# A change to a kernel

A Trainium2 kernel in raw Bass. Each change is traced through the code before it is run; then its result is given, and at the end why.

## The inputs

From the reference program:

~~~python
D_MODEL = 1024
BATCH = 1
SEQ = 128
DEPTH = 2
DEC_BATCH = 1
DEC_SEQ = 512
PAST_LEN = 128
GRID_W = 64
F_GROUPS = 4
F_GROUP_DIM = 64
F_WIDTH = F_GROUPS * F_GROUP_DIM
MLA_HEADS = 8
QK_NOPE = 64
QK_ROPE = 32
V_DIM = 64
Q_LORA = 256
KV_LORA = 128
MLA_WIDTH = MLA_HEADS * V_DIM
GLA_HEADS = 4
GLA_DK = 32
GLA_DV = 64
GLA_WIDTH = GLA_HEADS * GLA_DV
GLA_GATE_RANK = 16
GLA_TAU = 16.0
GLA_CHUNK = 64
D_FF = 4 * D_MODEL
N_BRANCH = 3
ROPE_BASE = 10000.0
NORM_EPS = 1e-6
Q_BLOCK = 128
IN_SIZES = (F_WIDTH, Q_LORA, KV_LORA, QK_ROPE, GLA_HEADS * GLA_DK, GLA_HEADS * GLA_DK,
            GLA_WIDTH, GLA_WIDTH, GLA_GATE_RANK, GLA_GATE_RANK, N_BRANCH * D_MODEL)
D_IN = F_WIDTH + Q_LORA + KV_LORA + QK_ROPE + 2 * GLA_HEADS * GLA_DK + 2 * GLA_WIDTH + 2 * GLA_GATE_RANK + N_BRANCH * D_MODEL
kernel_name = 'hybrid_fourier_mla_gla_prefix_dit_step'
~~~

The reference program's inputs, by name, type and shape:

~~~text
x_prompt: float32 [1, 128, 1024]
x_sample: float32 [1, 512, 1024]
c: float32 [1, 1024]
cache_mla_ckv: float32 [1, 2, 128, 128]
cache_mla_krope: float32 [1, 2, 128, 32]
state_gla: float32 [1, 2, 2, 4, 32, 64]
c_ctx: float32 [1024]
w_mod: float32 [2, 1024, 6144]
b_mod: float32 [2, 6144]
norm1_g: float32 [2, 1024]
w_in: float32 [2, 1024, 4544]
mla_q_norm_g: float32 [2, 256]
mla_kv_norm_g: float32 [2, 128]
w_q_up: float32 [2, 256, 768]
w_kv_up: float32 [2, 128, 1024]
gla_wa2_f: float32 [2, 16, 128]
gla_ba_f: float32 [2, 128]
gla_wa2_b: float32 [2, 16, 128]
gla_ba_b: float32 [2, 128]
gla_norm_g: float32 [2, 256]
w_o_fourier: float32 [2, 256, 1024]
w_o_mla: float32 [2, 512, 1024]
w_o_gla: float32 [2, 256, 1024]
w_out: float32 [2, 1024, 1024]
norm2_g: float32 [2, 1024]
w_ff1: float32 [2, 1024, 4096]
w_ff2: float32 [2, 4096, 1024]
final_norm_g: float32 [1024]
~~~

## The kernel

This version passes the check below. Parts that the changes do not touch are left out, as marked.

~~~python
from contextlib import ExitStack
import numpy as np
import concourse.bass as bass
from concourse import mybir
ALU = mybir.AluOpType
ACT = mybir.ActivationFunctionType
AX = mybir.AxisListType
F32 = mybir.dt.float32
F32R = mybir.dt.float32r
U8 = mybir.dt.uint8
P = 128
D = 1024
KT = D // P
# ... lines 14 to 41 left out
OUT0 = MIX0 + 3 * KT
FF0 = OUT0 + KT
# ... lines 44 to 50 left out
PAIRS = FRONT_TILES + 5 * KT + OUT_TILES + FF_BLOCKS * 2 * KT
# ... lines 52 to 55 left out
G_PREP = sum(GATE_GLUE)
G_LEVELS = G_PREP + sum(GATE_BLOCK) + sum(GATE_PREP)
GATE_LAST = 7
G_LAST = 2 * KT * KT - GATE_LAST
assert G_LEVELS + 8 * GATE_LEVEL == 2 * KT * KT
UNITS = 6 * DEPTH
UNIT_PAIRS = KT // 2
MOD_PAIRS = UNITS * UNIT_PAIRS
START_PAIRS = 2 * UNIT_PAIRS
FIRST_PAIRS = START_PAIRS
def mods_after(s):
# ... lines 67 to 76 stand in the diff
    return 0
MOD_FROM = [START_PAIRS + sum(mods_after(t) for t in range(s)) for s in range(MAIN + 1)]
assert MOD_FROM[MAIN] == MOD_PAIRS
def stream_order():
    order = [("main", 0), ("main", 1)]
    for s in range(MAIN):
        if s + 2 < MAIN:
            order.append(("main", s + 2))
        order += [("mod", n) for n in range(2 * MOD_FROM[s], 2 * MOD_FROM[s + 1])]
    return order
ORDER = stream_order()
# ... lines 88 to 93 left out
def by_sevens(s):
    i = s % PER
    if MIX0 <= i < OUT0:
        m, q = divmod(i - MIX0, 3)
        return m >= 1 and q < 2
    f, q = divmod(i - FF0, 2 * KT)
    return f >= 0 and q in (range(4, KT) if f == 0 else range(KT))
def leads(s):
    i = s % PER
    return by_sevens(s) and ((i - MIX0) % 3 == 0 if i < OUT0 else (i - FF0) % 2 == 0)
def in_mix(s):
    return MIX0 <= s % PER < OUT0
# ... lines 106 to 120 left out
def whole_product(o):
# ... lines 122 to 124 left out
    return o < O_FF or not by_sevens(FF0 + o - O_FF)
# ... lines 126 to 130 left out
def product_of(s, half):
# ... lines 132 to 134 left out
    elif i < OUT0:
        m, q = divmod(i - MIX0, 3)
        n = done(O_MIX + 5 * m + (q if q < 2 else 3 + half))
    else:
        n = done(O_OUT + (i - OUT0))
# ... lines 140 to 152 left out
V_BMOD = 0
# ... lines 154 to 157 left out
V_BA = V_KVG + 1
# ... lines 159 to 201 left out
    def at(self, sem, n, layer=None):
        per, start = self.per_layer[id(sem)]
        return (self.layer if layer is None else layer) * per + n + start
# ... lines 205 to 208 left out
def build(nc, xT, cond, first, stream, small, vecs, table, dft, mask, yT, ckvT_out, krT_out, st_out, x_kept):
    per_layer = {}
    at = [-(-nc.sbuf_base // 32) * 32]
# ... lines 212 to 215 left out
    with ExitStack() as ctx:
# ... lines 217 to 221 left out
        uh = sb("hid_hi_parts", [P, KT, TOK], F32R)
        ul = sb("hid_lo_parts", [P, KT, TOK], F32R)
        diff_lo_ff = nc.alloc_sbuf_tensor_at("diff_lo_parts", [P, KT, TOK], F32R, offset=at[0])
        M = sb("merged", [P, KT, TOK])
# ... lines 226 to 237 left out
        modv = sb("modulation", [P, 6 * KT, 2])
# ... lines 239 to 248 left out
        gqk = sb("gla_q_k", [P, 2, TOK])
# ... lines 250 to 262 left out
        pair_free = [sem(f"pair_free{j}", PAIRS // 2) for j in range(2)]
# ... lines 264 to 277 left out
        h_ready = sem("h_ready", 4 * KT)
# ... lines 279 to 345 left out
        hid_sq = sem("hid_sq", 32)
        hid_hi = sem("hid_hi", 32)
        hid_ready = sem("hid_ready", 32)
# ... lines 349 to 357 left out
        h_full = sem("h_full", 2)
        diff_sum = sem("diff_sum", 8)
# ... lines 360 to 407 left out
        OT = gqk
# ... lines 409 to 411 left out
        R, tmp, hid = gqk[:, 0, :], gqk[:, 1, :], gr
        s1_sb = (lat[:, 0:4 * P].rearrange("p (k n) -> p k n", k=4),
                 gqk[:, 0, 0:4 * P].rearrange("p (k n) -> p k n", k=4))
# ... lines 415 to 432 left out
        def half_cols(h):
            return slice(h * HALF, (h + 1) * HALF)
        def half_groups(h):
            return ((0, slice(0, CTX)), (1, slice(CTX, HALF))) if h == 0 else ((1, slice(HALF, TOK)),)
# ... lines 437 to 440 left out
        def quarter(t, r, c):
            return t[:, 4 * r:4 * r + 4, half_cols(c)]
# ... lines 443 to 470 left out
        def block_bank(s, n):
            odd = not in_mix(s) and s % PER % 4 != FF0 % 4
# ... lines 473 to 488 left out
        def _(sp):
# ... lines 490 to 502 left out
            for n in range(KT):
                ks, cols = slice(n % 4 * 2, n % 4 * 2 + 2), half_cols(HALVES[n // 4])
# ... lines 505 to 508 left out
        def _(pool):
# ... lines 510 to 515 left out
            def block_sums(s):
                s1, b = s1_sb[in_mix(s)], BLOCK[s]
                a11, a12, a21, a22 = raw_half(s, 0), raw_half(s, 1), raw_half(s + 1, 0), raw_half(s + 1, 1)
                for t in (s, s + 1):
                    r = PLACE["main", t]
                    pool.wait_ge(raw_in[r % RAW], 16 * (r // RAW + 1))
                if b > 0:
                    pool.wait_ge(block_lo, b - SEVEN + 3)
                nc.gpsimd.tensor_tensor(s1, a21, a22, ALU.add).then_inc(block_sum, 1)
                pool.wait_ge(block_sum, 4 * b // SEVEN + 1)
                nc.gpsimd.tensor_tensor(a21, a11, a21, ALU.subtract).then_inc(block_sum, 1)
                pool.wait_ge(block_lo, b + 1)
                pool.wait_ge(block_sum, 4 * b // SEVEN + 2)
                nc.gpsimd.tensor_tensor(a11, s1, a11, ALU.subtract).then_inc(block_sum, 1)
# ... lines 530 to 535 stand in the diff
                    pool.dma_start(cst[:, C_ID:C_N], table[:, C_ID:C_N]).then_inc(table_in, 16)
                    pool.dma_start(mask_f, mask).then_inc(mask_in, 16)
                    pool.dma_start(sm[:, :], small[0]).then_inc(small_in, 16)
                else:
                    pool.wait_ge(mm_done, e.at(mm_done, 0))
                pool.dma_start(U[:, U_DFT:U_NEG + P], dft).then_inc(dft_in, 16)
                pool.wait_ge(lora_ready, e.at(lora_ready, 1))
                pool.dma_start(ckvT_out[e.layer], ckvT[:, 0:CTX]).then_inc(ckv_out, 16)
                pool.dma_start(krT_out[e.layer], misc[0:32, 0:CTX]).then_inc(ckv_out, 16)
                pool.wait_ge(states_ready, e.at(states_ready, 1))
                pool.dma_start(st_out[e.layer], states[:, :, 0, :]).then_inc(state_out, 16)
                pool.wait_ge(og_mm, e.at(og_mm, 1))
                src = xT if e.layer == 0 else x_kept
                pool.wait_ge(gate_scratch_free, e.at(gate_scratch_free, 1))
                for m in range(1, KT):
                    block_sums(e.layer * PER + MIX0 + 3 * m)
                    pool.wait_ge(gate_used, e.at(gate_used, m + 1))
# ... lines 553 to 558 stand in the diff
                if e.layer + 1 < DEPTH:
                    pool.wait_ge(mm_done, e.at(mm_done, done(O_FF + 2 * KT * (FF_BLOCKS - 1) + KT)))
                    pool.dma_start(sm[:, :], small[e.layer + 1]).then_inc(small_in, 16)
                    for k in range(KT):
                        pool.wait_ge(pair_free[k % 2], e.at(pair_free[k % 2], (PAIRS - KT + k) // 2 + 1))
                        pool.dma_start(x_kept[:, k, :], x[:, k, :]).then_inc(x_out[k], 16)
            pool.wait_ge(ckv_out, DEPTH * 32)
            pool.wait_ge(state_out, DEPTH * 16)
        @block.tensor
        def _(pe):
            e = Engine(pe, per_layer)
# ... lines 570 to 579 left out
            def banks_read(o):
                pe.wait_ge(pair_free[o % 2], e.at(pair_free[o % 2], o // 2))
# ... lines 582 to 584 left out
            def half_step(o, s, k, h, hi, lo):
                for n, (w, a) in enumerate(((wh, hi), (wh, lo), (wl, hi))):
                    last = mm(pair(o)[:, h, :], weight(w, s, k), a[:, k, half_cols(h)],
# ... lines 588 to 590 left out
            def half_mean_square(h, n, squared):
                pe.wait_ge(sums, e.at(sums, n))
                mm(ps[:, 4 + h, 0:HALF], tab(C_ONE), M[:, 0, half_cols(h)], start=True, stop=False)
                pe.wait_ge(half_squared, e.at(half_squared, squared))
                mm(ps[:, 4 + h, 0:HALF], tab(C_ONE), M[:, KT - 1, half_cols(h)],
                   start=False, stop=True).then_inc(meansq, 1)
            def last_two(b, o, i, hi, lo):
                for p, h in enumerate(HALVES):
                    for j in range(2):
# ... lines 600 to 606 left out
                        if p == 1:
                            modulation(i + j)
            def first_two(o, i, n, behind):
                for p, h in enumerate(HALVES):
                    lag = NORM_LAG[p]
                    for k in range(KT + lag):
                        if k < KT:
                            pe.wait_ge(h_ready, e.at(h_ready, 2 * KT * n + KT * p + k + 1))
# ... lines 615 to 625 left out
            def first_step(o, i, k, h, p):
                s = e.layer * PER + i
                for n, (w, a) in enumerate(((wh, hh), (wh, hl), (wl, hh))):
                    last = mm(pair(o)[:, h, :], weight(w, s, k), a[:, k, half_cols(h)],
# ... lines 630 to 669 left out
            def modulation(i):
                s = e.layer * PER + i
                for u in unit_ends(s - 2):
                    turn_unit(u)
                for n in range(MOD_FROM[s], MOD_FROM[s + 1]):
                    mod_pair(n)
            def mean_square():
                pe.wait_ge(sums, 1)
                for h in range(2):
                    mm(ps[:, 4 + h, 0:HALF], tab(C_ONE), M[:, 0, half_cols(h)], start=True, stop=False)
                pe.wait_ge(x_squared, KT)
                for h in range(2):
                    last = mm(ps[:, 4 + h, 0:HALF], tab(C_ONE), M[:, KT - 1, half_cols(h)], start=False, stop=True)
                last.then_inc(meansq, 1)
            def pair_by_sevens(o, i, free):
                s = e.layer * PER + i
                mix, b = in_mix(s), BLOCK[s]
                for n in range(SEVEN):
                    pe.wait_ge(block_lo, b + n + 1)
                    if n in free:
                        used = free[n]
                        pe.wait_ge(pair_free[used % 2], e.at(pair_free[used % 2], used // 2 + 1))
# ... lines 692 to 706 left out
                modulation(i)
                modulation(i + 1)
# ... lines 709 to 737 left out
            for e.layer in range(DEPTH):
                first_two(0, 0, 0, e.layer > 0)
                modulation(0)
                modulation(1)
                for q in range(2, FRONT_TILES):
# ... lines 743 to 745 left out
                    modulation(q)
# ... lines 747 to 780 left out
                for a in range(2):
                    pe.wait_ge(pair_free[a], e.at(pair_free[a], FRONT_TILES // 2))
# ... lines 783 to 977 left out
                for m in range(KT):
# ... lines 979 to 981 left out
                    for q in range(2 if m == 0 else 0):
# ... lines 983 to 986 left out
                        modulation(i + q)
# ... lines 988 to 990 left out
                    for b, ks in enumerate((range(0, 2), range(2, 6), range(6, 8))):
                        used = (o - 1, o + 1, o + 2)[b]
                        if m > 0 or b > 0:
                            pe.wait_ge(pair_free[used % 2], e.at(pair_free[used % 2], used // 2 + 1))
                        product(branch_banks(b), i + 2, uh, ul, ks)
                    modulation(i + 2)
                two_products(O_OUT, OUT0, hh, hl, m_ready, 0, MIX_LAG)
                modulation(OUT0)
                modulation(OUT0 + 1)
                for q in range(2, OUT_TILES - 2):
                    tile_ready(OUT0 + q)
                    banks_read(O_OUT + q)
                    product(pair(O_OUT + q), OUT0 + q, hh, hl)
                    modulation(OUT0 + q)
                last_two(0, O_OUT + OUT_TILES - 2, OUT0 + OUT_TILES - 2, hh, hl)
                for f in range(FF_BLOCKS):
                    i, o = FF0 + 2 * KT * f, O_FF + 2 * KT * f
                    for q in range(4 if f == 0 else 0):
# ... lines 1009 to 1014 left out
                        modulation(i + q)
# ... lines 1016 to 1019 left out
                    for q in range(KT if f < FF_BLOCKS - 1 else KT - 2):
                        tile_ready(i + KT + q)
                        banks_read(o + KT + q)
                        for k in range(KT):
                            if q == 0:
                                pe.wait_ge(hid_ready, e.at(hid_ready, KT * f + k + 1))
                            k_step(pair(o + KT + q), e.layer * PER + i + KT + q, k, uh, ul, k == 0, k == KT - 1)
                        modulation(i + KT + q)
                last_two(1, PAIRS - 2, PER - 2, uh, ul)
            half_mean_square(HALVES[1], 4, 8)
        @block.scalar
        def _(act):
            e = Engine(act, per_layer, act_step)
            fn = nc.scalar.activation
# ... lines 1034 to 1056 left out
            def hid_by_sevens(f, q, o):
                act.wait_ge(pair_free[q % 2], e.at(pair_free[q % 2], (o + q) // 2 + 1))
                e.link(fn(gqk[:, q % 2, :], gqk[:, q % 2, :], ACT.Relu))
                act.wait_ge(hid_ready, e.at(hid_ready, KT * f + q - 1))
                fn(hid[:, q % 2, :], gqk[:, q % 2, :], ACT.Square).then_inc(hid_sq, 1)
                act.wait_ge(hid_sq, e.at(hid_sq, KT * f + q + 1))
                copy(uh[:, q, :], hid[:, q % 2, :]).then_inc(hid_hi, 1)
# ... lines 1064 to 1066 left out
                    if n == 4:
                        act.wait_ge(p57_sb, BLOCK[s] // SEVEN + 1)
                    ready = (p1_sb, p5_sb, u2_sb)[n // 2]
                    copy(copies(s)[n // 2], ps[:, block_bank(s, n), 0:HALF]).then_inc(ready, 1)
                cast_entry(RING[s] + n + 4)
            def pair_by_sevens(f, q, o, first):
                for n in range(SEVEN):
                    pair_step(e.layer * PER + FF0 + 2 * KT * f + q, n)
                    if n == 1 and not first:
                        hid_by_sevens(f, q - 1, o)
                hid_by_sevens(f, q, o)
# ... lines 1078 to 1092 stand in the diff
                    act.wait_ge(mod_turned, u)
                copy(mrow(u), ps[:, unit_bank(u), :]).then_inc(mod_row, 1)
            def modulation(i):
                for u in unit_ends(e.layer * PER + i - 1):
                    unit_row(u)
            def square(k):
                fn(M[:, k, :], x[:, k, :], ACT.Square).then_inc(x_squared, 1)
            def rsqrt(dst, src, link):
                link(fn(dst, src, ACT.Ln, bias=eps))
                return fn(dst, dst, ACT.Exp, scale=-0.5)
            def norm_factor():
                act.wait_ge(meansq, 1)
                rsqrt(halves(R), ps[:, 4:6, 0:HALF], e.link).then_inc(rstd, 1)
            def half_norm_factor(h, n, layer):
                act.wait_ge(meansq, e.at(meansq, n, layer))
                rsqrt(R[:, half_cols(h)], ps[:, 4 + h, 0:HALF], e.link).then_inc(rstd, 1)
            def half_square(k, h):
                cols = half_cols(h)
                fn(M[:, k, cols], x[:, k, cols], ACT.Square).then_inc(half_squared, 1)
            def last_two(b, i):
# ... lines 1113 to 1118 left out
                act.wait_ge(pair_free[0], e.at(pair_free[0], (O_OUT + OUT_TILES) // 2 if b == 0 else PAIRS // 2))
                half_square(KT - 2, HALVES[1])
                split_next(i)
                modulation(i)
            def last_square(b):
                act.wait_ge(pair_free[1], e.at(pair_free[1], (O_OUT + OUT_TILES) // 2 if b == 0 else PAIRS // 2))
                half_square(KT - 1, HALVES[1])
            def norm_part(n, p, k):
                cols = half_cols(HALVES[p])
                for g, gcols in half_groups(HALVES[p]):
                    shift = modv[:, 3 * n * KT + k, g:g + 1]
                    if by_scale(p, k):
                        ins = fn(M[:, k, gcols], M[:, k, gcols], ACT.Identity, bias=shift, scale=aff[:, n, k, g:g + 1])
                    else:
                        ins = fn(hh[:, k, gcols], M[:, k, gcols], ACT.Identity, bias=shift)
# ... lines 1134 to 1137 left out
            def norm(n, layer, b, i):
                act.wait_ge(mod_read, 6 * layer + (2 if n == 0 else 5))
                for p in range(2):
                    for k in range(KT):
                        act.wait_ge(xhat, e.at(xhat, 2 * KT * n + KT * p + k + 1, layer))
                        norm_part(n, p, k)
                        if p == 0 and k == 2:
                            split_next(i)
                            modulation(i)
# ... lines 1147 to 1162 left out
            fn(csf[:, :, :], cnd[:, :, :], ACT.Sigmoid).then_inc(cond_sig, 1)
# ... lines 1164 to 1176 left out
            for e.layer in range(DEPTH):
                for q in range(FRONT_TILES):
                    act.wait_ge(mm_done, e.at(mm_done, q + 1))
                    split_next(q)
                    dst = (cq[:, 0, :], cq[:, 1, :], ckvT[:, 0:TOK], misc, zfT[:, 0, :], zfT[:, 1, :], gvT[:, 0, :],
                           gvT[:, 1, :], gqk[:, 0, :], gqk[:, 1, :], gr[:, 0, :], gr[:, 1, :])[q]
                    scale = float(G_DK) ** -0.5 if q == 8 else 1.0
                    ins = fn(halves(dst), pair(q), ACT.Copy, scale=scale)
                    ins.then_inc(pair_free[q % 2], 1)
                    modulation(q)
                    if q == 2:
                        act.wait_ge(pair_free[0], e.at(pair_free[0], 2))
                        act.wait_ge(pair_free[1], e.at(pair_free[1], 1))
                        fn(M[:, 0:2, :], cq, ACT.Square, scale=2.0)
                        fn(M[:, 5, :], ckvT[:, 0:TOK], ACT.Square).then_inc(lora_sq, 1)
                    if q == 4:
                        act.wait_ge(lora_ms, e.at(lora_ms, 1))
                        for a in range(2):
                            fn(halves(M[:, 6 + a, :]), ps[:, 4 + 2 * a:6 + 2 * a, 0:HALF], ACT.Ln, bias=eps)
                        e.link(fn(M[:, 5, 0:1], M[:, 5, 0:1], ACT.Copy))
                        fn(M[:, 6:8, :], M[:, 6:8, :], ACT.Exp, scale=-0.5).then_inc(lora_rstd, 1)
                    if q == 6:
                        act.wait_ge(lora_ready, e.at(lora_ready, 1))
                        act.wait_ge(la_mm, e.at(la_mm, 1))
                        for d in range(2):
                            fn(halves(la_e[d]), ps[:, 4 + 2 * d:6 + 2 * d, 0:HALF], ACT.Abs, bias=vl(e.layer, V_BA + d))
                            fn(halves(la_u[d]), ps[:, 4 + 2 * d:6 + 2 * d, 0:HALF], ACT.Identity,
                               bias=vl(e.layer, V_BA + d)).then_inc(la_u_ready, 1)
                        act.wait_ge(la_u_ready, e.at(la_u_ready, 2))
                        for d in range(2):
                            ins = fn(la_e[d], la_e[d], ACT.Exp, scale=-1.0)
                        e.link(ins)
                        for d in range(2):
                            fn(la_e[d], la_e[d], ACT.Ln, bias=1.0).then_inc(la_log, 1)
                    if q >= 10:
                        act.wait_ge(pair_free[q % 2], e.at(pair_free[q % 2], q // 2 + 1))
                        fn(M[:, q - 10, :], gr[:, q - 10, :], ACT.Sigmoid).then_inc(r_sig, 1)
# ... lines 1214 to 1238 left out
                def exponent(n):
# ... lines 1240 to 1246 left out
                    fn(dst, src, ACT.Exp, bias=stat[:, 0, n % 4:n % 4 + 1],
# ... lines 1248 to 1276 left out
                for u in range(BLOCKS + 1):
# ... lines 1278 to 1286 left out
                    if u == 15:
                        act.wait_ge(gd_diff, e.at(gd_diff, 1))
                        fn(KD[:, 0, :], KD[:, 0, :], ACT.Exp, scale=1 / TAU)
                    if u == 16:
                        fn(KD[:, 1, :].rearrange("p (c n) -> p c n", c=NCH), FB[:, 1, :, 0:CH], ACT.Exp,
                           scale=1 / TAU).then_inc(gd_exp, 1)
                def decays(lv):
                    act.wait_ge(e_diff, e.at(e_diff, lv + 1))
                    fn(E[:, lv % 2, :, :], E[:, lv % 2, :, :], ACT.Exp, scale=1 / TAU).then_inc(e_exp, 1)
# ... lines 1296 to 1300 left out
                fn(QD[:, 0, :].rearrange("p (c n) -> p c n", c=NCH), FB[:, 0, :, 1:CH + 1], ACT.Exp, scale=1 / TAU)
                fn(QD[:, 1, :], QD[:, 1, :], ACT.Exp, scale=1 / TAU)
                fn(gdec[:, :, :], FB[:, :, :, CH], ACT.Exp, scale=1 / TAU).then_inc(gd_exp, 1)
# ... lines 1304 to 1315 left out
                for k in range(6):
                    copy(uh[:, k, :], M[:, k, :]).then_inc(cat_hi, 1)
                act.wait_ge(state_out, e.at(state_out, 16))
                act.wait_ge(og_mm, e.at(og_mm, 1))
                for f_, dst in ((ACT.Copy, OT), (ACT.Square, OSQ)):
                    for t in range(2):
                        fn(dst[:, t, CTX:TOK], ps[:, t, :], f_)
                    ins = fn(dst[:, :, 0:CTX], ps[:, 2, 0:2 * CTX].rearrange("p (t n) -> p t n", t=2), f_)
# ... lines 1324 to 1327 left out
                for k in range(6, KT):
                    act.wait_ge(og_cat, e.at(og_cat, k - 5))
                    copy(uh[:, k, :], M[:, k, :]).then_inc(cat_hi, 1)
                for m in range(KT):
# ... lines 1332 to 1335 left out
                    fn(G[:, 0, :], x[:, m, :], ACT.Sigmoid).then_inc(gate_used, 1)
                    for q in range(2 if m == 0 else 0):
                        act.wait_ge(mm_done, e.at(mm_done, done(o + q)))
                        fn(halves(G[:, 1 + q, :]), pair(o + q), ACT.Sigmoid).then_inc(pair_free[(o + q) % 2], 1)
                        split_next(i + q)
                        modulation(i + q)
                        for n in range(2 * q, 2 * q + 2):
                            cast_diff(True, n)
                    if m > 0:
                        for n in range(SEVEN):
                            pair_step(e.layer * PER + i, n)
                        for q in range(2):
                            act.wait_ge(pair_free[(o + q) % 2], e.at(pair_free[(o + q) % 2], (o + q) // 2 + 1))
                            fn(G[:, 1 + q, :], G[:, 1 + q, :], ACT.Sigmoid).then_inc(mix_sig, 1)
                            modulation(i + q)
# ... lines 1351 to 1354 left out
                    modulation(i + 2)
# ... lines 1356 to 1358 left out
                for q in range(OUT_TILES - 2):
                    split_next(OUT0 + q)
                    modulation(OUT0 + q)
                    act.wait_ge(pair_free[q % 2], e.at(pair_free[q % 2], (O_OUT + q) // 2 + 1))
                    square(q)
                last_two(0, OUT0 + OUT_TILES - 2)
                norm(1, e.layer, 0, OUT0 + OUT_TILES - 1)
                for f in range(FF_BLOCKS):
                    if f == 1:
                        act.preload_act_table_set(LN)
                    i, o = FF0 + 2 * KT * f, O_FF + 2 * KT * f
                    for q in range(4 if f == 0 else 0):
# ... lines 1371 to 1387 stand in the diff
                        modulation(i + q + 1)
                    hid_by_sevens(f, KT - 1, o)
                    for q in range(KT if f < FF_BLOCKS - 1 else KT - 2):
                        split_next(i + KT + q)
                        modulation(i + KT + q)
                        if f == FF_BLOCKS - 1:
                            act.wait_ge(pair_free[q % 2], e.at(pair_free[q % 2], (o + KT + q) // 2 + 1))
                            square(q)
                last_two(1, PER - 2)
                if e.layer + 1 < DEPTH:
                    norm(0, e.layer + 1, 1, PER - 1)
# ... lines 1399 to 1401 left out
        def _(dve):
            e = Engine(dve, per_layer, dve_step)
            v = nc.vector
            tt, ts, stt, cp = v.tensor_tensor, v.tensor_scalar, v.scalar_tensor_tensor, v.tensor_copy
            def low(dst, full, hi):
                return tt(dst, full, hi.bitcast(F32), ALU.subtract)
            def low_entry(r):
# ... lines 1409 to 1411 left out
                if whole:
                    dve.wait_ge(w_hi, 2 * PLAIN[s] - 1 + n)
                    ins = low(place(wl, r), raw_half(s, n), place(wh, r))
# ... lines 1415 to 1418 left out
                low(place(wl, r), block_source(s, n), place(wh, r)).then_inc(block_lo, 1)
# ... lines 1420 to 1422 left out
            def hid_low(f, q):
                dve.wait_ge(hid_hi, e.at(hid_hi, KT * f + q + 1))
                low(ul[:, q, :], hid[:, q % 2, :], uh[:, q, :]).then_inc(hid_ready, 1)
            def pair_step(s, o, n, tiles):
# ... lines 1427 to 1431 left out
                if n == 1:
                    dve.wait_ge(p1_sb, no)
                    tt(tiles[0][:, half_cols(0)], bank, p1, ALU.add)
                if n == 3:
                    dve.wait_ge(p5_sb, no)
                    tt(p57, bank, p5, ALU.add).then_inc(p57_sb, 1)
                if n == 5:
                    tt(tiles[0][:, half_cols(1)], bank, u2, ALU.add).then_inc(pair_free[o % 2], 1)
                if n == 6:
                    tt(tiles[1][:, half_cols(0)], bank, u2, ALU.add).then_inc(pair_free[(o + 1) % 2], 1)
                low_entry(RING[s] + n + 4)
                if n == 4:
                    dve.wait_ge(u2_sb, no)
                    dve.wait_ge(p57_sb, no)
                    tt(tiles[1][:, half_cols(1)], p57, u2, ALU.add)
            def pair_by_sevens(f, q, o, first):
                for n in range(SEVEN):
                    if n == 1:
                        dve.wait_ge(hid_sq, e.at(hid_sq, KT * f + q - 1))
                    if n == 4:
                        dve.wait_ge(hid_sq, e.at(hid_sq, KT * f + q))
                    pair_step(e.layer * PER + FF0 + 2 * KT * f + q, o + q, n, (gqk[:, 0, :], gqk[:, 1, :]))
                    if f == 0 and first and n == 1:
                        low_diff(False, 3)
                    if n == 0 and not first:
                        hid_low(f, q - 2)
                    if n == 2 and not first:
# ... lines 1459 to 1465 stand in the diff
                base = 0 if mix else 4
                if n == 2:
                    dve.wait_ge(diff_sum, e.at(diff_sum, base + 1))
                if n == 3:
                    dve.wait_ge(diff_sum, e.at(diff_sum, base + 3))
                dst, a, b = ((b11, b12, b11), (b12, b22, b12), (b22, b22, b11), (b21, b21, b22))[n]
                tt(dst, a, b, ALU.subtract).then_inc(diff_sum, 1)
            def low_diff(mix, n):
                dve.wait_ge(diff_cast, e.at(diff_cast, (0 if mix else 4) + n + 1))
                low(diff_lo(mix, n), diff(mix, n), diff_hi(mix, n)).then_inc(diff_ready, 1)
            def unit_read(u):
# ... lines 1477 to 1481 left out
                bias = vl(l, V_BMOD + part * KT, KT).rearrange("p (c j) -> p c j", c=2).unsqueeze(3)
                ins = tt(modv[:, cols, :].rearrange("p (c j) a -> p c j a", c=2),
                         ps[:, unit_bank(u), 0:16].rearrange("p (j c a) -> p c j a", j=4, c=2),
                         bias.to_broadcast([P, 2, 4, 2]), ALU.add)
                if part in (1, 4):
# ... lines 1487 to 1489 left out
                    ins = stt(aff[:, n, :, :], modv[:, cols, :], 1.0, gain, ALU.add, ALU.mult)
                ins.then_inc(mod_read, 1)
            def modulation(i):
                for u in unit_ends(e.layer * PER + i - 3):
                    unit_read(u)
            def add_square(k):
                dve.wait_ge(x_squared, e.at(x_squared, square_of[0] + k + 1))
                ins = tt(M[:, 0, :], M[:, 0, :], M[:, k, :], ALU.add)
# ... lines 1498 to 1502 left out
            def add_half(k, o, gate, h):
                for g, src, cols in groups(o):
                    if (cols.start >= HALF) == (h == 1):
                        ins = stt(x[:, k, cols], src, modv[:, gate * KT + k, g:g + 1], x[:, k, cols], ALU.mult, ALU.add)
                return ins
            def half_sum(b, p):
                cols = half_cols(HALVES[p])
                dve.wait_ge(half_squared, e.at(half_squared, 4 * b + 2 * p + 1))
                tt(M[:, 0, cols], M[:, 0, cols], M[:, KT - 2, cols], ALU.add).then_inc(sums, 1)
            def last_two(b, o, gate):
# ... lines 1513 to 1519 left out
                add_half(KT - 2, o, gate, HALVES[1]).then_inc(pair_free[0], 1)
            def last_add(o, gate):
                dve.wait_ge(mm_done, e.at(mm_done, done(o)))
                add_half(KT - 1, o, gate, HALVES[1]).then_inc(pair_free[1], 1)
            def hat(n, p, k):
                if by_scale(p, k):
                    cols = half_cols(HALVES[p])
                    return tt(M[:, k, cols], x[:, k, cols], R[:, cols], ALU.mult)
                for g, cols in half_groups(HALVES[p]):
                    ins = stt(M[:, k, cols], x[:, k, cols], aff[:, n, k, g:g + 1], R[:, cols], ALU.mult, ALU.mult)
                return ins
            def norm_low(n, layer, p, k):
                dve.wait_ge(h_hi, e.at(h_hi, 2 * KT * n + KT * p + k + 1, layer))
                if by_scale(p, k):
                    cols = half_cols(HALVES[p])
                    ins = low(hl[:, k, cols], M[:, k, cols], hh[:, k, cols])
                else:
                    for g, cols in half_groups(HALVES[p]):
                        ins = stt(hl[:, k, cols], M[:, k, cols], modv[:, 3 * n * KT + k, g:g + 1],
                                  hh[:, k, cols].bitcast(F32), ALU.add, ALU.subtract)
                ins.then_inc(h_ready, 1)
            def norm(n, layer, b, o, i, gate, ahead=2):
                dve.wait_ge(mod_read, 6 * layer + (2 if n == 0 else 5))
                for p in range(2):
                    dve.wait_ge(rstd, e.at(rstd, 2 * b + p + 1))
                    for k in range(KT + ahead):
# ... lines 1546 to 1551 left out
                        if p == 0 and k == 2:
                            split_next(i)
                            modulation(i)
                        if p == 0 and k == 3:
                            last_add(o + 1, gate)
                        if p == 0 and k == KT - 1:
                            split_next(i + 1)
                            modulation(i + 1)
# ... lines 1560 to 1567 left out
            def mix_low(k):
                dve.wait_ge(m_hi, e.at(m_hi, k + 1))
                low(hl[:, k, :], M[:, k, :], hh[:, k, :]).then_inc(m_ready, 1)
            def add_to_x(k, o, gate):
                for g, src, cols in groups(o):
                    ins = stt(x[:, k, cols], src, modv[:, gate * KT + k, g:g + 1], x[:, k, cols], ALU.mult, ALU.add)
# ... lines 1574 to 1579 left out
            tt(cs[:, :, 0:2], csf[:, :, :], cnd[:, :, :], ALU.mult).then_inc(cond_ready, 1)
# ... lines 1581 to 1590 left out
            for e.layer in range(DEPTH):
                for q in range(FRONT_TILES):
                    split_next(q)
                    modulation(q)
# ... lines 1595 to 1597 left out
                    if q == 4:
                        dve.wait_ge(lora_rstd, e.at(lora_rstd, 1))
                        e.link(ts(M[:, 6, :], M[:, 6, :], ATT_SCALE, None, ALU.mult))
                        for t in range(2):
                            stt(cq[:, t, :], cq[:, t, :], vl(e.layer, V_QG + t), M[:, 6, :], ALU.mult, ALU.mult)
                        stt(ckvT[:, 0:TOK], ckvT[:, 0:TOK], vl(e.layer, V_KVG), M[:, 7, :], ALU.mult, ALU.mult).then_inc(lora_ready, 1)
                    if q == 7:
# ... lines 1605 to 1608 left out
                        for d in range(2):
                            for c in range(NCH):
                                ins = v.tensor_tensor_scan(FB[:, d, c, 1:CH + 1], la_u[d][:, c * CH:(c + 1) * CH],
                                                           zero.to_broadcast([P, CH]), 0.0, ALU.add, ALU.min)
# ... lines 1613 to 1625 left out
                for t in range(2):
                    dve.wait_ge(r_sig, e.at(r_sig, t + 1))
                    tt(gr[:, t, :], gr[:, t, :], M[:, t, :], ALU.mult)
                dve.wait_ge(dft_mm, e.at(dft_mm, 4))
                tt(rt[0:32, 0, :], misc[0:32, CTX:TOK], tab(C_COS, LAT, slice(0, 32)), ALU.mult)
                e.link(tt(rt[0:32, 1, :], misc[64:96, CTX:TOK], tab(C_COS, LAT, slice(64, 96)), ALU.mult))
# ... lines 1632 to 1635 left out
                for g in range(4):
                    ins = tt(kr[32 * g:32 * g + 32, CTX:TOK], rt[0:32, 0, :], rt[0:32, 1, :], ALU.add)
# ... lines 1638 to 1649 left out
                def rope(p):
# ... lines 1651 to 1653 left out
                    tt(rt[0:64, 0, :], ps[0:64, bank, :], tab(C_COS, LAT, slice(0, 64)), ALU.mult)
                    e.link(tt(rt[0:64, 1, :], ps[64:128, bank, :], tab(C_COS, LAT, slice(64, 128)), ALU.mult))
                    for g in range(2):
                        ins = tt(qr[b][64 * g:64 * g + 64, CTX:TOK], rt[0:64, 0, :], rt[0:64, 1, :], ALU.add)
# ... lines 1658 to 1663 left out
                def normalise(n):
# ... lines 1665 to 1667 left out
                    ts(p, p, stat[:, 2, n % 4:n % 4 + 1], None, ALU.mult).then_inc(p_ready, 1)
# ... lines 1669 to 1678 left out
                def decay_difference(d, dst, lo_):
                    tt(dst.rearrange("p (c n) -> p c n", c=NCH), FB[:, d, :, CH:CH + 1].to_broadcast([P, NCH, CH]),
                       FB[:, d, :, lo_:lo_ + CH], ALU.subtract).then_inc(gd_diff, 1)
                dve.wait_ge(ckv_out, e.at(ckv_out, 32))
                for u in range(BLOCKS + 2):
# ... lines 1684 to 1697 left out
                    if u in (17, 18):
                        dve.wait_ge(gd_exp, e.at(gd_exp, 1))
                        d = u - 17
                        ins = tt(KD[:, d, :], KD[:, d, :], gqk[:, 1, :], ALU.mult)
                        if d == 1:
                            ins.then_inc(gd_ready, 1)
                def differences(lv):
# ... lines 1705 to 1707 left out
                    tt(level(E[:, b], 0, s, 1), prefix(0, s, 1, 1), middle(0, s), ALU.subtract)
                    tt(level(E[:, b], 0, s, 0), middle(1, s), prefix(1, s, 0, 0), ALU.subtract)
                    tt(level(E[:, b], 1, s, 0), middle(0, s), prefix(0, s, 0, 1), ALU.subtract)
                    tt(level(E[:, b], 1, s, 1), prefix(1, s, 1, 0), middle(1, s), ALU.subtract).then_inc(e_diff, 1)
# ... lines 1712 to 1719 left out
                tt(QKl[:, 0, :, :], E[:, 0, :, :], gqk[:, :, :], ALU.mult).then_inc(level_ready, 1)
                gate_splits(G_PREP, G_LEVELS)
                own = tab(C_BM, 256)
                for d in range(2):
                    dve.wait_ge(u_mm, e.at(u_mm, d + 1))
                    for j in range(4):
                        slot = j if d == 0 or j == 0 else 4 - j
                        u = ps[:, U_BANK[2 * d + j // 2], (j % 2) * 256:(j % 2 + 1) * 256]
                        ins = tt(states[:, d, slot, :], u, own, ALU.mult)
# ... lines 1729 to 1731 left out
                for slot in (1, 2, 3):
                    for d in range(2):
                        c = slot if d == 0 else 5 - slot
                        old = states[:, d, slot - 1, :] if slot > 1 else sm[:, SM_ST + d * 256:SM_ST + (d + 1) * 256]
                        ins = stt(states[:, d, slot, :], old, gdec[:, d, c:c + 1], states[:, d, slot, :],
                                  ALU.mult, ALU.add)
# ... lines 1738 to 1740 left out
                tt(QD, QD, gqk[:, 0:1, :].to_broadcast([P, 2, TOK]), ALU.mult)
                for lv in range(1, 9):
                    if lv < 6:
                        differences(lv + 1)
                    if lv < 8:
                        if lv >= 2:
                            dve.wait_ge(score_mm, e.at(score_mm, lv - 1))
                        if lv < 7:
                            dve.wait_ge(e_exp, e.at(e_exp, lv + 1))
                            ins = tt(QKl[:, lv % 2, :, :], E[:, lv % 2, :, :], gqk[:, :, :], ALU.mult)
                        else:
                            ins = stt(QKl[:, lv % 2, 0, :], gqk[:, 0, :], 2.0 * D, gqk[:, 1, :], ALU.mult, ALU.mult)
                        ins.then_inc(level_ready, 1)
                    if lv >= 2:
                        dve.wait_ge(score_mm, e.at(score_mm, lv))
                        if lv == 2:
                            dve.wait_ge(first_sb, e.at(first_sb, 1))
                        for h in range(G_HEADS):
                            v.copy_predicated(Ts[:, h, CTX:TOK].rearrange("p (c n) -> p c n", n=CH),
                                              msk[:, lv - 1:lv, :].to_broadcast([P, 4, CH]),
                                              ps[:, h, :].rearrange("p (c n) -> p c n", n=CH))
                        for h in range(2):
                            ins = v.copy_predicated(Ts[:, h::2, 0:CTX], msk[:, lv - 1:lv, :].to_broadcast([P, 2, CH]),
# ... lines 1764 to 1774 stand in the diff
                    tt(M[:, 6 + t, :], M[:, 6 + t, :], gr[:, t, :], ALU.mult).then_inc(og_cat, 1)
                for k in range(6, KT):
                    dve.wait_ge(cat_hi, e.at(cat_hi, k + 1))
                    ins = low(ul[:, k, :], M[:, k, :], uh[:, k, :])
# ... lines 1779 to 1793 stand in the diff
                        modulation(i)
                        modulation(i + 1)
                    out = halves(M[:, m, :])
                    for b in range(3):
                        if b == 0:
                            dve.wait_ge(gate_used, e.at(gate_used, m + 1))
                            for g in (o, o + 1) if m == KT - 1 else ():
                                dve.wait_ge(pair_free[g % 2], e.at(pair_free[g % 2], g // 2 + 1))
                        elif m == 0:
                            g = o + b - 1
                            dve.wait_ge(pair_free[g % 2], e.at(pair_free[g % 2], g // 2 + 1))
                        else:
                            dve.wait_ge(mix_sig, e.at(mix_sig, 2 * (m - 1) + b))
                        r = o + 2 + b
                        dve.wait_ge(mm_done, e.at(mm_done, done(r)))
                        dst = out if b == 0 else halves(tmp)
                        tt(dst, branch_banks(b), halves(G[:, b, :]), ALU.mult).then_inc(pair_free[r % 2], 1)
                        if b > 0:
                            low_entry(RING[e.layer * PER + i + 2] + 3 + b)
                        dve.wait_ge(pair_free[r % 2], e.at(pair_free[r % 2], r // 2 + 1))
                        if b == 1:
                            e.link(tt(out, out, halves(tmp), ALU.add))
# ... lines 1816 to 1822 stand in the diff
                                mix_low(k)
                    modulation(i + 2)
                for k in range(4, KT):
                    mix_low(k)
                square_of[0] = 0
                dve.wait_ge(mod_read, 6 * e.layer + 3)
                for q in range(OUT_TILES):
                    dve.wait_ge(x_back[q], e.at(x_back[q], 16))
                for q in range(OUT_TILES - 2):
                    dve.wait_ge(mm_done, e.at(mm_done, done(O_OUT + q)))
                    add_to_x(q, q, 2).then_inc(pair_free[q % 2], 1)
                    if q >= 2:
                        add_square(q - 1)
                    split_next(OUT0 + q)
                    modulation(OUT0 + q)
                last_two(0, O_OUT + OUT_TILES - 2, 2)
                norm(1, e.layer, 0, O_OUT + OUT_TILES - 2, OUT0 + OUT_TILES - 2, 2)
                dve.wait_ge(mod_read, 6 * e.layer + 5)
                square_of[0] = KT - 2
                for f in range(FF_BLOCKS):
# ... lines 1843 to 1863 stand in the diff
                        modulation(i + q)
                        modulation(i + q + 1)
                    for q in range(KT - 2, KT):
                        hid_low(f, q)
                    for q in range(KT if f < FF_BLOCKS - 1 else KT - 2):
                        if f == 0 and q == 0:
                            dve.wait_ge(mod_read, 6 * e.layer + 6)
                        dve.wait_ge(mm_done, e.at(mm_done, done(o + KT + q)))
                        add_to_x(q, q, 5).then_inc(pair_free[q % 2], 1)
                        if f == FF_BLOCKS - 1 and q >= 2:
                            add_square(q - 1)
                        split_next(i + KT + q)
                        modulation(i + KT + q)
# ... lines 1877 to 1880 left out
            for p, h in enumerate(HALVES):
                dve.wait_ge(rstd, e.at(rstd, 3 + p))
                for k in range(KT):
# ... lines 1884 to 1886 left out
                    cols = half_cols(h)
                    stt(M[:, k, cols], x[:, k, cols], g, R[:, cols], ALU.mult, ALU.mult).then_inc(fin_y, 1)
# ... lines 1889 to 1993 left out
~~~

## The check

Each version is built for the chip and then run in the instruction-level simulator with its race detector on. The run must end, and the outputs must be finite and agree with the reference within bounds. A version can fail by a data race, a semaphore race, a deadlock, NaN or inf, wrong values, a read of memory that it has not written, or a refusal by the build. The simulator fills memory that was never written with NaN and refuses most reads of bytes that still belong to an earlier tile. The race detector takes semaphore waits and drains, with what follows from them, as order. Queue order serves between TensorE's matmuls and transposes, except in the row-tile case below; on another engine it does not order a compute instruction's write after an earlier compute instruction's read, whatever the distance. It also counts as data races, when nothing orders them, two engines on one PSUM bank and 32-partition quadrant, reads included; two matmuls from different row tiles of one tiling mode into one bank and quadrant; and two Pool instructions in which different Q7 cores both read or both write the same 16 partitions, the cores being counted from each operand's start partition. A wait on an engine's compute instruction covers its earlier compute instructions. Most reads of SBUF or PSUM bytes last written under another tensor's name are refused, padding included.

## Change 1, to the kernel above

~~~diff
--- before.py
+++ after.py
@@ -67,10 +67,10 @@
     l, i = divmod(s, PER)
     if MIX0 <= i < OUT0:
         m, q = divmod(i - MIX0, 3)
-        return int(q == 0 or (m, q) == (0, 1))
-    if OUT0 <= i < OUT0 + (5 if l == 0 else 3):
+        return int(q == 0 or q == 2 and m in (3, 7))
+    if OUT0 < i <= OUT0 + (4 if l == 0 else 2):
         return 1
-    if l == 0 and FF0 + 1 <= i < FF0 + 3:
+    if l == 0 and i - FF0 in (1, 2):
         return 1
     if l == 0 and FF0 + KT < i < FF0 + 48:
         return int((i - FF0) % 16 in (9, 10, 12, 13))
@@ -530,6 +530,12 @@
                 pool.wait_ge(block_lo, b + 2)
                 pool.wait_ge(block_sum, 4 * b // SEVEN + 3)
                 nc.gpsimd.tensor_tensor(a12, a12, a11, ALU.subtract).then_inc(block_sum, 1)
+            def full_h(n):
+                for k, cols, g in ((2 * n, half_cols(1), 1), (2 * n + 1, half_cols(1), 1),
+                                   *((2 * n + 1, c, g) for g, c in half_groups(0))):
+                    ins = nc.gpsimd.tensor_scalar(M[:, k, cols], M[:, k, cols], modv[:, 3 * KT + k, g:g + 1], None, ALU.add)
+                if n % 2 == 1:
+                    ins.then_inc(h_full, 1)
             for e.layer in range(DEPTH):
                 if e.layer == 0:
                     pool.wait_ge(mod_mm, START_PAIRS)
@@ -553,6 +559,9 @@
                     pool.dma_start(x[:, m, :], src[:, m, :]).then_inc(x_back[m], 16)
                 pool.wait_ge(mod_turned, 4 if e.layer == 0 else 11)
                 pool.dma_start(x[:, 0, :], src[:, 0, :]).then_inc(x_back[0], 16)
+                pool.wait_ge(h_ready, e.at(h_ready, 4 * KT))
+                for n in range(4):
+                    full_h(n)
                 for s in LEADERS:
                     if s // PER == e.layer and not in_mix(s):
                         block_sums(s)
@@ -1078,15 +1087,6 @@
             def cast_diff(mix, n):
                 act.wait_ge(diff_sum, e.at(diff_sum, (0 if mix else 4) + n + 1))
                 copy(diff_hi(mix, n), diff(mix, n)).then_inc(diff_cast, 1)
-            def full_h(n):
-                for k in (2 * n, 2 * n + 1):
-                    cols = half_cols(1)
-                    ins = fn(M[:, k, cols], M[:, k, cols], ACT.Identity, bias=modv[:, 3 * KT + k, 1:2])
-                for g, cols in half_groups(0):
-                    k = 2 * n + 1
-                    ins = fn(M[:, k, cols], M[:, k, cols], ACT.Identity, bias=modv[:, 3 * KT + k, g:g + 1])
-                if n % 2 == 1:
-                    ins.then_inc(h_full, 1)
             def unit_row(u):
                 act.wait_ge(mod_mm, UNIT_PAIRS * (u + 1))
                 if u >= 1:
@@ -1371,17 +1371,15 @@
                         act.wait_ge(mm_done, e.at(mm_done, done(o + q)))
                         split_next(i + q)
                         fn(halves(gqk[:, q % 2, :]), pair(q), ACT.Relu).then_inc(pair_free[q % 2], 1)
+                        if q >= 2:
+                            cast_diff(False, 2 * q - 4)
+                            cast_diff(False, 2 * q - 3)
+                            act.wait_ge(pair_free[q % 2], e.at(pair_free[q % 2], (o + q) // 2 + 1))
+                            act.wait_ge(hid_ready, e.at(hid_ready, q - 1))
+                            fn(hid[:, q % 2, :], gqk[:, q % 2, :], ACT.Square).then_inc(hid_sq, 1)
                         act.wait_ge(hid_sq, e.at(hid_sq, KT * f + q + 1))
                         copy(uh[:, q, :], hid[:, q % 2, :]).then_inc(hid_hi, 1)
                         modulation(i + q)
-                        if q == 0:
-                            act.wait_ge(h_ready, e.at(h_ready, 4 * KT))
-                        if q < 2:
-                            full_h(2 * q)
-                            full_h(2 * q + 1)
-                        else:
-                            cast_diff(False, 2 * q - 4)
-                            cast_diff(False, 2 * q - 3)
                     for q in range(4 if f == 0 else 0, KT, 2):
                         pair_by_sevens(f, q, o, q == (4 if f == 0 else 0))
                         modulation(i + q)
@@ -1459,7 +1457,7 @@
                         hid_low(f, q - 1)
             def quarter_in_full(n):
                 ins = tt(diff(True, n), quarter(hh, *QUARTER[n]).bitcast(F32), quarter(hl, *QUARTER[n]).bitcast(F32), ALU.add)
-                if n == 3:
+                if n >= 1:
                     e.link(ins)
             def make_diff(mix, n):
                 b11, b12, b22, b21 = (diff(mix, c) for c in range(4))
@@ -1764,11 +1762,17 @@
                                                     ps[:, 4 + h, 0:2 * CH].rearrange("p (t n) -> p t n", t=2))
                         ins.then_inc(score_sb, 1)
                     gate_splits(G_LEVELS + GATE_LEVEL * (lv - 1), min(G_LEVELS + GATE_LEVEL * lv, G_LAST))
+                quarter_in_full(0)
+                quarter_in_full(1)
+                make_diff(True, 0)
                 dve.wait_ge(og_mm, e.at(og_mm, 1))
                 for k in range(6):
                     dve.wait_ge(cat_hi, e.at(cat_hi, k + 1))
                     low(ul[:, k, :], M[:, k, :], uh[:, k, :]).then_inc(cat_ready, 1)
                 gate_splits(G_LAST, 2 * KT * KT)
+                quarter_in_full(2)
+                make_diff(True, 1)
+                make_diff(True, 2)
                 dve.wait_ge(og_rstd, e.at(og_rstd, 1))
                 for t in range(2):
                     e.link(stt(M[:, 6 + t, :], OT[:, t, :], vl(e.layer, V_GG + t), OR[:, t, :], ALU.mult, ALU.mult))
@@ -1779,15 +1783,16 @@
                     ins.then_inc(cat_ready, 1)
                 dve.wait_ge(cat_ready, e.at(cat_ready, KT))
                 dve.sem_inc(gate_scratch_free, 1)
-                for n in range(4):
-                    quarter_in_full(n)
                 for m in range(KT):
                     i, o = MIX0 + 3 * m, O_MIX + 5 * m
                     for q in range(2 if m == 0 else 0):
-                        make_diff(True, 2 * q)
-                        make_diff(True, 2 * q + 1)
                         split_next(i + q)
                         modulation(i + q)
+                        if q == 0:
+                            quarter_in_full(3)
+                            make_diff(True, 3)
+                            low_diff(True, 0)
+                            low_diff(True, 1)
                     if m > 0:
                         for n in range(SEVEN):
                             pair_step(e.layer * PER + i, o, n, (G[:, 1, :], G[:, 2, :]))
@@ -1816,7 +1821,7 @@
                         if b == 2:
                             tt(out, out, halves(tmp), ALU.add).then_inc(gate_scratch_free, 1)
                         if m == 0:
-                            for n in ((0, 1), (2,), (3,))[b]:
+                            for n in ((2,), (3,), ())[b]:
                                 low_diff(True, n)
                         if m == KT - 1:
                             for k in ((0, 1, 2), (3,), ())[b]:
@@ -1843,21 +1848,24 @@
                     i, o = FF0 + 2 * KT * f, O_FF + 2 * KT * f
                     for q in range(4 if f == 0 else 0):
                         split_next(i + q)
-                        dve.wait_ge(pair_free[q % 2], e.at(pair_free[q % 2], (o + q) // 2 + 1))
-                        tt(hid[:, q % 2, :], gqk[:, q % 2, :], gqk[:, q % 2, :], ALU.mult).then_inc(hid_sq, 1)
-                        dve.wait_ge(hid_hi, e.at(hid_hi, KT * f + q + 1))
-                        low(ul[:, q, :], hid[:, q % 2, :], uh[:, q, :]).then_inc(hid_ready, 1)
-                        modulation(i + q)
-                        if q == 1:
-                            dve.wait_ge(h_full, e.at(h_full, 2))
-                            make_diff(False, 0)
-                            make_diff(False, 1)
+                        if q < 2:
+                            dve.wait_ge(pair_free[q % 2], e.at(pair_free[q % 2], (o + q) // 2 + 1))
+                            tt(hid[:, q % 2, :], gqk[:, q % 2, :], gqk[:, q % 2, :], ALU.mult).then_inc(hid_sq, 1)
                         if q == 2:
                             make_diff(False, 2)
                             make_diff(False, 3)
                             low_diff(False, 0)
                         if q == 3:
                             low_diff(False, 1)
+                        dve.wait_ge(hid_hi, e.at(hid_hi, KT * f + q + 1))
+                        low(ul[:, q, :], hid[:, q % 2, :], uh[:, q, :]).then_inc(hid_ready, 1)
+                        modulation(i + q)
+                        if q == 1:
+                            dve.wait_ge(h_full, e.at(h_full, 1))
+                            make_diff(False, 0)
+                            dve.wait_ge(h_full, e.at(h_full, 2))
+                            make_diff(False, 1)
+                        if q == 3:
                             low_diff(False, 2)
                     for q in range(4 if f == 0 else 0, KT, 2):
                         pair_by_sevens(f, q, o, q == (4 if f == 0 else 0))
~~~

### Trace

1. The hunks, in order.
- `mods_after`: which main tiles are followed by a modulation pair.
- Pool: new `full_h(n)`, in-place adds on M, incrementing `h_full`, called after `h_ready`.
- ACT: its `full_h` removed.
- ACT, FF q=0..3: squares for q=2,3 move in from DVE; `cast_diff(False)` moves earlier; the `h_ready` wait goes.
- DVE `quarter_in_full`: links for n>=1.
- DVE after the score levels: quarters 0,1,2 and mix differences 0,1,2 move earlier.
- DVE m=0: quarter 3, difference 3 and lows 0,1 go to q=0; lows 2,3 to b=0 and b=1.
- DVE FF q=0..3: reordered, squares only for q<2, split `h_full` waits.

2. Do the modulation pairs still add up? MOD_PAIRS is 12*4=48 and START_PAIRS is 8, so 40 are needed. Layer 0: mix had 9, now 8 plus m=3 and m=7 at q=2, which is 10; OUT had 5, now 4 (OUT0+1..+4); FF gives 2 plus 12 (9,10,12,13,25,...,45). That is 28. Layer 1: 10+2=12. The total is 40, so the assert holds.

3. Where do units end? Layer 0: unit 2 (12 pairs) ended at m=2, q=0 and now ends at m=3, q=0. Unit 3 (16) ends at m=6, q=0 both ways; unit 4 (20) at OUT0+2; unit 5 (24) at FF0+2. Layer 1 starts at 36: unit 9 (40) moves from m=2 to m=3, unit 10 (44) stays at m=6, unit 11 (48) at OUT0+2. Pool's `mod_turned` waits for 4 and 11 therefore meet the same points, and `mod_read` 3 is reached by m=4, before OUT.

4. Can unit 3's first pair, now at m=3 q=2, block on unit 2's read? DVE reads unit 2 three steps after its end, at m=4 q=0, behind `pair_step` of m=4, which needs later PE work. If both units had one bank, PE would wait for ever. In the old order unit 4 ended at OUT0+2 and unit 5 began at OUT0+3, before that unit's row copy (ACT, one step later) and turn (two steps later). Those two neighbours could not share a bank that way, which points to alternating banks. `unit_bank` and `mod_pair` are left out, so this stays a residual risk. ACT's row copy at m=3 q=1 precedes the turn at q=2.

5. Raw ring: the new q=2 pairs follow main tiles i+3 and i+4, at m=3 the next block's two raw tiles, and PE needs both modulation tiles before the products of those main tiles. Four live tiles fit a ring of four, since the slots before hold the already consumed q=0 modulation tiles. RAW and the ring waits are left out; nothing printed shows it smaller.

6. Pool `full_h`. Operands are M, SBUF fp32, with a [P,1] modv scalar; no PSUM, so legal for Pool. n=0 covers k=0 and 1 in half 1 and k=1 in half 0; n=3 covers k=6,7: the same pieces as the removed ACT form. Are M's writers and readers finished? DVE `norm_low` waits `h_hi` from ACT and increments `h_ready`; the 32nd covers all earlier DVE reads and, through `h_hi`, ACT's work. modv for parts 3 and 4 was written by DVE before that. Pool waits for exactly 32. Each instruction starts at partition 0 on all 128 and touches disjoint columns, so no Q7 core reads another's partitions and the Trainium skill's page on the GPSIMD engine, which denies a barrier between cores, is not tripped.

7. Does `h_full` 1 cover what it must? It comes after n=1, so k=0..3 are full. `make_diff(False, 0)` is b11=b12-b11, with k 0..3 only. `make_diff(False, 1)` reads b22, k 4..7, after `h_full` 2. Covered.

8. Does Pool's new wait starve anyone? `block_sums` for FF0+4 now stands behind `h_ready` 32. Entries are cast four ahead, two plain tiles; the last norm splits at OUT0+7 reach FF0+1. The first cast of the FF0+4 block falls at `split_next(FF0+2)`, after the norm on both ACT and DVE. No cycle.

9. ACT/DVE at FF q=2. ACT: Relu, cast 0 (`diff_sum` 5), cast 1 (6), own `pair_free`, `hid_ready`>=1, Square, `hid_sq` 3, copy, `hid_hi` 3. DVE: makes differences 2,3, then low 0 after cast 0, then waits `hid_hi` 3. DVE's differences 0,1 at q=1 are already issued, so no loop. q=3: casts 2,3 need 7,8, given at q=2; `hid_ready`>=2 came at q=1.

10. Is hid[:,0] safe when ACT squares q=2 into it? DVE low of q=0 read it, and `hid_ready` 1 covers that; ACT's own copy of q=0 is ordered through `hid_hi` 1 to DVE and back. gqk[:,0] is rewritten by DVE in `pair_step` q=4 n=1, after `hid_sq`>=3, ACT's square of q=2; tile 1 waits for 4. The switch of `hid_sq` incrementers is ordered, as ACT waited for 2 before issuing its 3.

11. What leaves with ACT's `h_ready` wait? ACT's reads of M differences wait on `diff_sum`, which follows DVE's `h_full`, Pool, and `h_ready`. The order survives transitively, also for later squares into M.

12. Mix differences. Quarters 0 and 1 are followed by a link on 1, whose wait covers 0; difference 0 then reads both. Quarter 2 is linked before differences 1 and 2; 2 also waits `diff_sum` 1. Quarter 3 is linked before 3, which waits 3. The write-after-read pairs inside DVE (0 reads b12, 1 writes it) are the same instruction pairs in the same order, with more instructions between.

13. Is the memory of `diff(True)` free before `og_mm`? DVE has waited `score_mm` 8, so the level operands are read. Quarter 2 goes after `og_mm`, quarter 3 after `cat_ready`, a staging that fits regions released step by step. The definitions of `diff`, `diff_lo` and `diff_hi` are left out, so an alias cannot be settled. Lows 0,1 at q=0 wait for ACT casts 0,1, which follow gate product o; PE needs nothing later from DVE for that product. Lows 2,3 come after all four differences.

14. Weighing: every printed order closes. The riskiest new access is Pool's in-place write of M, closed by `pool.wait_ge(h_ready, e.at(h_ready, 4 * KT))` before and DVE's `h_full` waits after. Residual risk sits in unseen aliases of `diff(True)` (a race) and unseen bank or ring sizes (a deadlock). The forecast is a pass.

Verdict before the run: it passes the check (chance of passing: 75 in 100).

### Result

The version passed the check. It also gave the right result on a Trainium2 chip.

## Why change 1 passed

A near version failed with a data race:

~~~text
RaceCondition: Single-core race (core 0)
READ(mix_diff_a_62) without proper synchronization with prior op WRITE(mix_diff_a_62) which is DVE instruction #396, but this READ is only synchronized with DVE instructions through #386.
Prior Instruction I-20045 : DVE TensorTensor out=[dt.float32@mix_diff_a_62_set+1280:[[3840, 128], [1, 1280]]] in=[dt.float32@h_hi_parts_51_set+320:[[5120, 128], [640, 4], [1, 320]], dt.float32@h_lo_parts_52_set+320:[[5120, 128], [640, 4], [1, 320]]] op=AluOpType.add 
[cut]
~~~

From that version to this one:

~~~diff
--- before.py
+++ after.py
@@ -68,8 +68,8 @@
     if MIX0 <= i < OUT0:
         m, q = divmod(i - MIX0, 3)
-        return int(q == 0 or (m, q) == (KT - 1, 2))
-    if OUT0 < i <= OUT0 + (4 if l == 0 else 3):
+        return int(q == 0 or q == 2 and m in (3, 7))
+    if OUT0 < i <= OUT0 + (4 if l == 0 else 2):
         return 1
-    if l == 0 and i - FF0 in (1, 2, 4):
+    if l == 0 and i - FF0 in (1, 2):
         return 1
     if l == 0 and FF0 + KT < i < FF0 + 48:
@@ -1458,5 +1458,5 @@
             def quarter_in_full(n):
                 ins = tt(diff(True, n), quarter(hh, *QUARTER[n]).bitcast(F32), quarter(hl, *QUARTER[n]).bitcast(F32), ALU.add)
-                if n >= 2:
+                if n >= 1:
                     e.link(ins)
             def make_diff(mix, n):
~~~

The weakest place is the mix differences, which now start before all four quarters exist. The kernel above linked only at `n == 3`, which covered every quarter before any `make_diff(True, ...)`. Now DVE issues `quarter_in_full(0)`, `quarter_in_full(1)`, `make_diff(True, 0)`. The last computes `b11 = b12 - b11`, so it reads both quarters just written. `if n >= 1: e.link(ins)` orders quarter 1 and, since a wait covers the engine's earlier instructions, quarter 0.

The near version had `if n >= 2`, so neither quarter was linked before that read. Its message names the write as DVE #396, at +1280 of `mix_diff_a_62`. A quarter is 4 x 320 = 1280 elements, and the inputs start at +320 of `h_hi_parts` and `h_lo_parts`, the second column half: this is quarter 1. The read was ordered only through #386. The reader's id is cut off; it is likely `make_diff(True, 0)`.

The rule comes from the check's statement and the message. The Trainium skill's Vector engine page agrees: the DRAIN does not make a same-engine read-after-write safe. The other hunk only moves modulation pairs.

Pool's new adds on M are closed by `pool.wait_ge(h_ready, e.at(h_ready, 4 * KT))` before them and DVE's `h_full` waits after them.

The trace in hindsight. Step 12 decided it: the link on quarter 1 covers quarter 0 before difference 0 reads both.

One clause there is false: "in the same order, with more instructions between". Differences 1 and 2 were parted by `split_next` and `modulation` at q=0 and now stand next to each other. Difference 1 reads b22, difference 2 writes it, and its printed wait, `base + 1`, covers difference 0 only. The pass shows the checker accepts this; no printed line says why.

The pair counts (28 and 12) and the `diff_sum`, `hid_sq` and `hid_ready` values hold on recount. Steps 4, 5, 8 and 13 rested on left-out banks, ring size, cast entries and aliases. The run settles those doubts for this schedule.

To carry over. When a DVE consumer moves ahead of part of its producers, find which producer carries the link or wait, and check that it comes after every operand the moved consumer reads.
